# A change to a kernel

A Trainium2 kernel in raw Bass for eight cores. Each change is traced through the code before it is run; then its result is given, and at the end why.

## The inputs

From the reference program:

~~~python
D_MODEL = 1024
BATCH = 1
SEQ = 2048
DEPTH = 1
MIX_WIDTH = D_MODEL
HGRN_WIDTH = D_MODEL // 2
HGRN_EXPAND = 128
HGRN_HEADS = HGRN_WIDTH // HGRN_EXPAND
HGRN_DV = HGRN_WIDTH // HGRN_HEADS
HGRN_CHUNK = 64
FOX_WIDTH = MIX_WIDTH - HGRN_WIDTH
FOX_HEAD_DIM = 64
FOX_HEADS = FOX_WIDTH // FOX_HEAD_DIM
Q_BLOCK = 128
D_FF = 4 * D_MODEL
NORM_EPS = 1e-6
SPLIT_SIZES = (HGRN_WIDTH, HGRN_WIDTH, HGRN_WIDTH, HGRN_WIDTH,
               FOX_WIDTH, FOX_WIDTH, FOX_WIDTH, FOX_HEADS)
IN_COLS = sum(SPLIT_SIZES)
SPLIT_POINTS = tuple(int(v) for v in np.cumsum(SPLIT_SIZES)[:-1])
kernel_name = "hymba_hgrn2_fox_hybrid"
_drawn_inputs = setup_inputs
def setup_inputs(seed: int = 0) -> dict:
    key = jax.random.key(seed)
    ks = jax.random.split(key, 12)
    f32 = jnp.float32
    x = jax.random.normal(ks[0], (BATCH, SEQ, D_MODEL), f32)
    lower_bounds = 0.1 * jax.random.normal(ks[1], (DEPTH, HGRN_WIDTH), f32)
    norm1_w = 1.0 + 0.02 * jax.random.normal(ks[2], (DEPTH, D_MODEL), f32)
    w_in = jax.random.normal(ks[3], (DEPTH, D_MODEL, IN_COLS), f32) * D_MODEL ** -0.5
    fox_f_bias = jax.random.uniform(ks[4], (DEPTH, FOX_HEADS), f32, minval=0.0, maxval=3.0)
    q_norm_w = 1.0 + 0.02 * jax.random.normal(ks[5], (DEPTH, FOX_HEAD_DIM), f32)
    k_norm_w = 1.0 + 0.02 * jax.random.normal(ks[6], (DEPTH, FOX_HEAD_DIM), f32)
    hgrn_norm_w = 1.0 + 0.02 * jax.random.normal(ks[7], (DEPTH, HGRN_DV), f32)
    w_out = jax.random.normal(ks[8], (DEPTH, MIX_WIDTH, D_MODEL), f32) * MIX_WIDTH ** -0.5
    norm2_w = 1.0 + 0.02 * jax.random.normal(ks[9], (DEPTH, D_MODEL), f32)
    w_up = jax.random.normal(ks[10], (DEPTH, D_MODEL, D_FF), f32) * D_MODEL ** -0.5
    w_down = jax.random.normal(ks[11], (DEPTH, D_FF, D_MODEL), f32) * D_FF ** -0.5
    return {"x": x, "lower_bounds": lower_bounds, "norm1_w": norm1_w, "w_in": w_in,
            "fox_f_bias": fox_f_bias, "q_norm_w": q_norm_w, "k_norm_w": k_norm_w,
            "hgrn_norm_w": hgrn_norm_w, "w_out": w_out, "norm2_w": norm2_w,
            "w_up": w_up, "w_down": w_down}
def setup_inputs(seed=0):
    import zlib
    import numpy as np
    out = dict(_drawn_inputs(seed))
    spreads = {}
    factors = {'q_norm_w': 8.0, 'k_norm_w': 8.0, 'hgrn_norm_w': 6.681, 'norm2_w': 3.372}
    for name, (base, spread) in spreads.items():
        noise = np.random.default_rng([zlib.crc32(name.encode()), seed]).standard_normal(out[name].shape)
        drawn = base * np.exp(spread * noise) if base else spread * noise
        out[name] = __import__('jax').numpy.asarray(drawn.astype(out[name].dtype))
    for name, factor in factors.items():
        out[name] = (out[name] * factor).astype(out[name].dtype)
    return out
~~~

## The kernel

This version passes the check below. Parts that the changes do not touch are left out, as marked.

~~~python
from contextlib import ExitStack
import concourse.bass as bass
from concourse import mybir
F32 = mybir.dt.float32
F32R = mybir.dt.float32r
ALU = mybir.AluOpType
ACT = mybir.ActivationFunctionType
AX = mybir.AxisListType
CORES = 8
P = 128
BANK = 512
S = 2048
DM = 1024
DT = DM // P
TT = S // P
OWN = TT // CORES
EARLIER = TT - OWN
HH = 4
FH = 8
FD = 64
# ... lines 21 to 25 left out
LV = 7
# ... lines 27 to 31 left out
FC = DFF // BANK
# ... lines 33 to 45 left out
SLOT = [g % 2 if g <= HF else (g + 1) % 2 if g <= OUT1 else (2, 1, 0)[(g - UP[0]) % 3] for g in range(GROUPS)]
BEFORE = [max((b for b in range(g) if SLOT[b] == SLOT[g]), default=None) for g in range(GROUPS)]
LAST = TT - 2
JOBS = [(g, n) for g in (HQ, HG, FQ, HF0, FK, FV) for n in range(OWN)] + [(g, n) for n in range(OWN, LAST) for g in (FK, FV)]
JOBS += [(g, n) for g in (FK, FV) for n in range(LAST, TT)] + [(HI, n) for n in range(OWN)]
# ... lines 51 to 55 left out
VALUE_COLS = slice(0, BANK // 2), slice(BANK // 2, BANK + FH)
VALUE_BANKS = [(5, 6) if n in (1, TT - 1) else (1, 2) for n in range(TT)]
def accumulators(g, n):
    if g == FV:
        return VALUE_BANKS[n]
    return (FIRST_BANK[g] + n if n < OWN else 7 if n == TT - 1 else 0,)
# ... lines 62 to 67 stand in the diff
PIECES = len(ROWS)
BOTH = PARTS
ROW_AT = [0, S - (BETWEEN + 1) * P]
SMALL = {"lb": BANK, "qk_w": 2 * FD, "hgrn_w": P, "f_bias": FH, "ff": DT * FH, "pad": FH * TT}
SMALL_AT = {name: sum(list(SMALL.values())[:i]) for i, name in enumerate(SMALL)}
def three_pass(nc, out, l_hi, l_lo, r_hi, r_lo, first, last):
    nc.tensor.matmul(out, l_hi, r_hi, start=first, stop=False)
    nc.tensor.matmul(out, l_hi, r_lo, start=False, stop=False)
    return nc.tensor.matmul(out, l_lo, r_hi, start=False, stop=last)
def bcast(row, n):
    return bass.AP(tensor=row.tensor, offset=row.offset, ap=[[0, P], [1, n]])
class Arena:
    def __init__(self, nc, base):
        self.nc, self.next, self.places, self.next_late = nc, (base + 31) // 32 * 32, {}, LATE
    def late(self, name, shape, dt=F32):
        assert self.next_late == LATE or self.next <= LATE
        size = 4
        for n in shape[1:]:
            size *= n
        at, self.next_late = self.next_late, self.next_late + size
        return self.nc.alloc_sbuf_tensor_at(name, shape, dt, offset=at)
# ... lines 89 to 97 left out
class Shared:
    def __init__(self, nc, ctx):
        def sb(name, shape, dt=F32):
            return ctx.enter_context(nc.sbuf_tensor(name, shape, dt))
        def sem(name):
            return ctx.enter_context(nc.semaphore(name))
        self.ident, self.ident_r = sb("ident", [P, P]), sb("ident_r", [P, P], F32R)
        self.later, self.later_r = sb("later", [P, P]), sb("later_r", [P, P], F32R)
        self.ones = sb("ones", [P, P])
        self.carry_r = sb("carry_r", [P, P], F32R)
        self.beyond, self.beyond_r = sb("beyond", [P, P]), sb("beyond_r", [P, P], F32R)
        self.neg_half = sb("neg_half", [P, FH])
        self.eps_fd, self.eps_p, self.eps_dm = (sb(n, [P, cols]) for n, cols in (("eps_fd", FH), ("eps_p", HH), ("eps_dm", 1)))
        self.small, self.one_less = sb("small", [P, sum(SMALL.values())]), sb("one_less", [P, BANK])
        self.lb, self.hgrn_w, self.f_bias = (self.packed(n) for n in ("lb", "hgrn_w", "f_bias"))
        self.qk_w = self.packed("qk_w").rearrange("p (two e) -> p two e", two=2)
        self.ff = self.packed("ff").rearrange("p (d h) -> p d h", d=DT)
        self.pad = self.packed("pad")
        self.w1 = sb("w1", [P, DT])
        raw = sb("raw", [P, PAIRS, 2, BANK])
        self.raw = [raw[:, k] for k in range(PAIRS)]
        self.w_hi = [sb(f"w_hi{k}", [P, DT, cols], F32R) for k, cols in enumerate((BANK, BANK + FH))]
        self.w_lo = [sb(f"w_lo{k}", [P, DT, cols], F32R) for k, cols in enumerate((BANK, BANK + FH))]
        self.rstd = sb("rstd", [P, TT])
        self.g_own, self.v_own, self.fox = (sb(n, [P, OWN, BANK]) for n in ("g_own", "v_own", "fox"))
        self.within, self.q_decayed = sb("within", [P, HH, OWN, P]), sb("q_decayed", [P, HH, OWN * P])
        self.kv, self.decay = sb("kv", [P, HH, P]), sb("decay", [P, HH])
        self.s0, self.s1 = sb("s0", [P, HH, P]), sb("s1", [P, HH, P])
        self.banks = ctx.enter_context(nc.psum_tensor("banks", [P, 8, BANK], F32))
        self.w1_in, self.w1_ready = sem("w1_in"), sem("w1_ready")
        self.first_w_in, self.first_w_hi = sem("first_w_in"), sem("first_w_hi")
        self.raw_in = [sem(f"raw_in{k}") for k in range(SLOTS)]
        (self.w_hi_done, self.w_lo_done, self.acc_ready, self.f_ready, self.i_ready, self.o_ready, self.up_ready,
         self.down_ready, self.small_in, self.pool_made, self.dve_made, self.cum_stored, self.acc_free) = (sem(n) for n in (
             "w_hi_done", "w_lo_done", "acc_ready", "f_ready", "i_ready", "o_ready", "up_ready", "down_ready",
             "small_in", "pool_made", "dve_made", "cum_stored", "acc_free"))
        self.turn_stored, self.v_stored = ([sem(f"{n}_stored{k}") for k in range(2)] for n in ("turn", "v"))
# ... lines 135 to 185 left out
def cut_lo(nc, dve, c, g, pairs=range(PAIRS)):
    for k in pairs:
# ... lines 188 to 193 left out
        for j in range(2):
            d = 2 * k + j
            m = nc.vector.scalar_tensor_tensor(c.w_lo[SLOT[g]][:, d, 0:BANK], raw[:, j], c.w1[:, d:d + 1],
                                               c.w_hi[SLOT[g]][:, d, 0:BANK].bitcast(F32), ALU.mult, ALU.subtract)
        m.then_inc(c.w_lo_done, 1)
class Tiles:
    def __init__(self, nc, ctx, arena, x, x_own):
        def sem(name):
            return ctx.enter_context(nc.semaphore("x_" + name))
        self.nc, self.x, self.x_own = nc, x, x_own
        self.raw = arena.put("x_raw", [P, 2, DT, P])
        self.raw_own = arena.put("x_raw_own", [P, PAIRS, OWN, 2, P], over="x_raw")
        self.hi, self.lo = arena.put("x_hi", [P, 2, DT, P], F32R), arena.put("x_lo", [P, 2, DT, P], F32R)
        self.first_in, self.x_in = ([sem(f"{n}{k}") for k in range(count)] for n, count in (("first_in", PAIRS), ("in", 2)))
        self.hi_done, self.lo_done = (sem(n) for n in ("hi_done", "lo_done"))
# ... lines 209 to 238 left out
    def product(self, pe, c, out, g, m, first_use, ds=range(DT)):
        for d in ds:
# ... lines 241 to 243 left out
            if not first_use:
                last = three_pass(self.nc, out, x_hi, x_lo, w_hi, w_lo, d == 0, d == DT - 1)
# ... lines 246 to 252 left out
            if d % 2 == 1:
                c.wait_lo(pe, g, d // 2)
                for e in (d - 1, d):
                    last = self.nc.tensor.matmul(out, self.hi[:, m % 2, e, :], c.w_lo[SLOT[g]][:, e, 0:BANK], start=False,
                                                 stop=e == DT - 1)
        return last
    def product_halves(self, pe, c, outs, g, m, first_use, ds=range(DT)):
        for d in ds:
            self.wait_cut(pe, m, d, ds)
            if first_use and d % 2 == 0:
                c.wait_hi(pe, g, d // 2)
                c.wait_lo(pe, g, d // 2)
            for out, cols in zip(outs, VALUE_COLS):
                last = three_pass(self.nc, out, self.hi[:, m % 2, d, :], self.lo[:, m % 2, d, :], c.w_hi[SLOT[g]][:, d, cols],
                                  c.w_lo[SLOT[g]][:, d, cols], d == 0, d == DT - 1)
        return last
# ... lines 269 to 280 stand in the diff
        self.q_tok, self.f_tok = (arena.put("r_" + n, [P, OWN, BANK], over="r_e", skip=skip)
                                  for n, skip in (("q_tok", 0), ("f_tok", 4 * OWN * BANK)))
# ... lines 283 to 289 stand in the diff
             "mask_step", "blank", "kept", "turned", "turn_out", "lnf_done", "b_done", "eb_done", "d_done", "e_done", "ql_done",
             "k_done", "kl_done", "decay_done", "a_ready", "masked_done", "a_done", "kdt_ready", "kdt_done", "kv_ready", "kv_done"))
# ... lines 292 to 297 stand in the diff
        self.c.wait_lo(pool, RINGED, PAIRS - 1)
        self.nc.gpsimd.memset(self.ql[:], 0.0).then_inc(self.blank, 1)
        self.nc.gpsimd.memset(self.kl[:], 0.0).then_inc(self.blank, 1)
        pool.wait_ge(self.blank, 2)
    def masks(self, pool):
# ... lines 303 to 309 stand in the diff
                                    channel_multiplier=1).then_inc(self.mask_step, 1)
            step += 1
            pool.wait_ge(self.mask_step, step)
# ... lines 313 to 319 stand in the diff
        pool.wait_ge(self.kept, 1)
        nc.gpsimd.memset(self.keep[:].rearrange("p (n w) -> p n w", w=P)[:, :, 0:1], 0.0).then_inc(self.kept, 1)
    def turn_tokens(self, pe, j):
        src = (self.q_tok, self.f_tok)[j // OWN][:, j % OWN]
        pe.wait_ge(self.turn_out, j)
        for h in range(HH):
            m = self.nc.tensor.transpose(self.small_ps[:, h * P:(h + 1) * P], src[:, h * P:(h + 1) * P], self.c.ident[:])
        m.then_inc(self.turned, 1)
    def copy_turned(self, act, j):
        act.wait_ge(self.turned, j + 1)
        dst = (self.q, self.f)[j // OWN][:, :, OWN - 1 - j % OWN, :]
        self.nc.scalar.copy(dst, self.small_ps[:].rearrange("p (h t) -> p h t", h=HH)).then_inc(self.turn_out, 1)
    def act_logs(self, act, h):
        act.wait_ge(self.turn_out, 2 * OWN)
        act.wait_ge(self.b_done, h)
        self.nc.scalar.activation(self.lnf[:], self.flat(self.f, h), ACT.Ln).then_inc(self.lnf_done, 1)
    def act_exponents(self, act, h, levels):
        for lvl in levels:
            act.wait_ge(self.d_done, 8 * h + lvl + 1)
            if lvl < LV:
                ev = self.halves(self.e[:, lvl, :], lvl)
                self.nc.scalar.activation(ev[:, :, 1, :], ev[:, :, 1, :], ACT.Exp)
                self.nc.scalar.activation(ev[:, :, 0, :], ev[:, :, 0, :], ACT.Exp, scale=-1.0).then_inc(self.e_done, 1)
            else:
                self.nc.scalar.activation(self.e[:, LV, :], self.e[:, LV, :], ACT.Exp, scale=-1.0).then_inc(self.e_done, 1)
# ... lines 345 to 349 left out
    def act_key(self, act, h):
        act.wait_ge(self.kdt_ready, h + 1)
        self.nc.scalar.copy(self.kdt[:, h, :], self.small_ps[:, 0:P]).then_inc(self.kdt_done, 1)
    def dve_sums(self, dve, h):
        dve.wait_ge(self.lnf_done, h + 1)
        dve.wait_ge(self.eb_done, h)
        if h == 0:
            dve.wait_ge(self.kept, 2)
        self.nc.vector.tensor_tensor_scan(self.b[:], self.keep[:], self.lnf[:], 0.0, ALU.mult, ALU.add).then_inc(self.b_done, 1)
# ... lines 359 to 364 stand in the diff
        for lvl in levels:
            w2 = 128 >> lvl if lvl < LV else P
            bv = self.b[:].rearrange("p (n w) -> p n w", w=w2)
            at = w2 // 2 - 1 if lvl < LV else P - 1
            self.nc.vector.tensor_tensor(self.e[:, lvl, :].rearrange("p (n w) -> p n w", w=w2), bv,
                                         bv[:, :, at:at + 1].broadcast_to([P, self.WIDTH // w2, w2]), ALU.subtract).then_inc(self.d_done, 1)
    def dve_queries(self, dve, h, levels):
        if h == 0 and levels[0] == 0:
            dve.wait_ge(self.blank, 2)
# ... lines 374 to 380 stand in the diff
                dst, src, by = self.c.q_decayed[:, h, :], self.flat(self.q, h), self.eb[:]
# ... lines 382 to 396 stand in the diff
    def pool_keys(self, pool, h, levels):
        pool.wait_ge(self.k_done, h + 1)
        for lvl in levels:
            pool.wait_ge(self.e_done, 8 * h + lvl + 1)
            if lvl < LV:
                pool.wait_ge(self.a_ready, OWN * h)
                dst, src, by = (self.halves(ap, lvl)[:, :, 0, :] for ap in (self.kl[:, lvl, :], self.k[:], self.e[:, lvl, :]))
            else:
                pool.wait_ge(self.kdt_ready, h)
                dst, src, by = self.kd[:], self.k[:], self.e[:, LV, :]
            self.nc.gpsimd.tensor_tensor(dst, src, by, ALU.mult).then_inc(self.kl_done, 1)
    def pe_levels(self, pe, h, chunk):
        n, t = OWN * h + chunk, slice(chunk * P, (chunk + 1) * P)
        pe.wait_ge(self.ql_done, 8 * h + 8)
# ... lines 411 to 418 stand in the diff
    def pe_states(self, pe):
        pe.wait_ge(self.kdt_done, HH)
        for h in range(HH):
            head = slice(h * P, (h + 1) * P)
            m = self.nc.tensor.matmul(self.small_ps[:, head], self.kdt[:, h, :], self.c.v_own[:, OWN - 1, head], start=True, stop=True)
        m.then_inc(self.kv_ready, 1)
class HeadKeys:
    def __init__(self, nc, ctx, arena, q_in, k_in):
        self.q_in, self.k_in = q_in, k_in
        self.kst, self.q = arena.put("kst", [P, S], F32R), arena.put("q", [P, 2, OWN * P], F32R)
        self.kst_loaded, self.q_loaded = ctx.enter_context(nc.semaphore("kst_loaded")), ctx.enter_context(nc.semaphore("q_loaded"))
    def load_queries(self, sp, h):
        pair, dims = h // 2, slice(h % 2 * FD, (h % 2 + 1) * FD)
        src = self.q_in.rearrange("(part pair) p t -> pair p part t", part=2)[pair][dims]
        for half in range(2):
            sp.dma_start(self.q[half * FD:(half + 1) * FD].bitcast(F32), src).then_inc(self.q_loaded, 16)
# ... lines 435 to 438 left out
                         self.k_in[part * FH // 2 + pair][dims, cols]).then_inc(self.kst_loaded, 16)
def first_pass(nc, c, ctx, block, tiles, arena, head_keys, inp, q_out, k_out, v_out, cum_out):
    def sb(name, shape, dt=F32):
        return arena.put("p_" + name, shape, dt)
    def sem(name):
# ... lines 444 to 456 stand in the diff
    v_stage, cb_t = sb("v_stage", [P, 2, BANK]), sb("cb_t", [P, P])
    sig = sb("sig", [P, OWN, BANK])
    work, normed, turned, qss, qrs = (arena.late("p_" + n, shape, dt) for n, shape, dt in (
        ("work", [P, BANK], F32), ("normed", [P, 2, BANK], F32), ("turned", [P, 2, FH, P], F32R),
        ("qss", [P, FH], F32), ("qrs", [P, FH], F32)))
    ff_hi, ff_ready, lb_step, lb_act = (sem(n) for n in ("ff_hi", "ff_ready", "lb_step", "lb_act"))
    x_squared, ss_step, rstd_done = (sem(n) for n in ("x_squared", "ss_step", "rstd_done"))
    x_tok_in = [sem(f"x_tok_in{k}") for k in range(OWN + 1)]
    squared, sig_done, f_step, weighed, head_sums, head_rstd, normed_done, turn_hi = (sem(n) for n in (
        "squared_heads", "sig_done", "f_step", "weighed", "head_sums", "head_rstd", "normed_done", "turn_hi"))
    turn_ready, turn_out, g_step, gate_read = (sem(n) for n in ("turn_ready", "turn_out", "g_step", "gate_read"))
    gl_dve, gl_act, gl_pe = (sem(n) for n in ("gl_dve", "gl_act", "gl_pe"))
# ... lines 469 to 472 left out
    def part_of(n):
        h, part = divmod(n - OWN, 3)
        return (h, part) if h < HH else (None, None)
    @block.sync
    def _(sp):
# ... lines 478 to 514 left out
        for n in range(OWN, LAST):
# ... lines 516 to 520 left out
        store_turn(TURNS + LAST - 1)
        tiles.load(sp, TT + 1)
        sp.wait_ge(within.a_done, OWN * HH)
# ... lines 524 to 528 left out
        store_turn(TURNS + LAST)
        tiles.load(sp, SECOND)
        load_group(sp, c, inp["weights"], HF, (2, 3))
        store_v(LAST)
# ... lines 533 to 538 left out
    def _(pool):
        def constants():
            made = c.pool_made
            nc.gpsimd.memset(c.ident[:], 0.0).then_inc(made, 1)
            nc.gpsimd.memset(c.later[:], 1.0).then_inc(made, 1)
            nc.gpsimd.memset(c.beyond[:], 0.0).then_inc(made, 1)
            nc.gpsimd.memset(c.ones[:], 1.0).then_inc(made, 1)
# ... lines 546 to 549 left out
            nc.gpsimd.memset(keep[:], 1.0).then_inc(made, 1)
            pool.wait_ge(made, 9)
            nc.gpsimd.affine_select(out=c.ident[:], in_=c.ident[:], compare_op=ALU.not_equal, fill=1.0, base=0,
# ... lines 553 to 557 left out
            nc.gpsimd.memset(keep[:, :, 0:1], 0.0).then_inc(made, 1)
            pool.wait_ge(made, 13)
        def token_rstd(n):
            pool.wait_ge(x_squared, n + 1)
            nc.gpsimd.tensor_tensor(ss[:, n:n + 1], ss[:, n:n + 1], c.eps_dm[:], ALU.add).then_inc(ss_step, 1)
            pool.wait_ge(ss_step, n + 1)
            nc.gpsimd.tensor_tensor(c.rstd[:, n:n + 1], ss[:, n:n + 1], c.neg_half[:, 0:1], ALU.pow).then_inc(rstd_done, 1)
        def rstd_of_heads(g, n):
            i = norm_index(g, n)
            pool.wait_ge(head_sums, i + 1)
            pool.wait_ge(normed_done, i)
            nc.gpsimd.tensor_tensor(qrs[:], qss[:], c.eps_fd[:], ALU.add).then_inc(head_rstd, 1)
            pool.wait_ge(head_rstd, 3 * i + 1)
            nc.gpsimd.tensor_tensor(qrs[:], qrs[:], c.neg_half[:], ALU.pow).then_inc(head_rstd, 1)
            pool.wait_ge(head_rstd, 3 * i + 2)
            nc.gpsimd.tensor_tensor(qrs[:], qrs[:], c.rstd[:, n:n + 1].broadcast_to([P, FH]), ALU.mult).then_inc(head_rstd, 1)
        constants()
        for n in range(OWN):
            token_rstd(n)
        within.keeps(pool)
        for n in range(OWN):
            rstd_of_heads(FQ, n)
        rstd_of_heads(FK, 0)
        within.blank_levels(pool)
        rstd_of_heads(FK, 1)
        token_rstd(OWN)
        for n in range(OWN, TT):
            h, part = part_of(n)
            if part in (0, 1):
                within.pool_keys(pool, h, (within.FIRST, within.SECOND)[part])
            rstd_of_heads(FK, n)
            if n + 1 < TT:
                token_rstd(n + 1)
            if n == OWN + 1:
                within.masks(pool)
    @block.scalar
    def _(act):
        def square_x(n):
            tok = x_tok_1 if n == 1 else x_tok
            act.wait_ge(x_tok_in[min(n, OWN)], 16 * max(1, n - OWN + 1))
            nc.scalar.activation(tok[:], tok[:], ACT.Square, accum_out=ss[:, n:n + 1]).then_inc(x_squared, 1)
        def square_heads(g, n):
            act.wait_ge(rstd_done, n + 1)
            act.wait_ge(c.acc_ready, JOB[(g, n)] + 1)
# ... lines 602 to 608 left out
        def sigmoid(g, n, dst, done, count):
            act.wait_ge(rstd_done, n + 1)
            act.wait_ge(c.acc_ready, JOB[(g, n)] + 1)
            nc.scalar.activation(dst, acc[JOB[(g, n)]], ACT.Sigmoid, scale=c.rstd[:, n:n + 1]).then_inc(done, 1)
# ... lines 613 to 637 left out
        within.copy_turned(act, 0)
# ... lines 639 to 642 left out
        within.copy_turned(act, 1)
# ... lines 644 to 646 left out
        for n in range(OWN):
            act.wait_ge(c.acc_free, JOB[(HF0, n)])
            sigmoid(HF0, n, within.f_tok[:, n], c.acc_free, n)
# ... lines 650 to 657 left out
        within.copy_turned(act, OWN)
        within.copy_turned(act, OWN + 1)
        within.act_logs(act, 0)
# ... lines 661 to 687 left out
        act.wait_ge(gl_pe, 2)
        nc.scalar.copy(cb_t[:], misc[:, P:2 * P]).then_inc(gl_act, 1)
    @block.vector
    def _(dve):
# ... lines 692 to 696 left out
        def recurrence_query(n):
            nc.vector.tensor_scalar(within.q_tok[:, n], bank(HQ, n), c.rstd[:, n:n + 1], float(P) ** -0.5, ALU.mult,
                                    ALU.mult).then_inc(c.acc_free, 1)
        def output_gate(n):
            src = bank(HG, n)
            dve.wait_ge(sig_done, n + 1)
            nc.vector.scalar_tensor_tensor(c.g_own[:, n], src, c.rstd[:, n:n + 1], sig[:, n], ALU.mult, ALU.mult).then_inc(c.acc_free, 1)
            dve.wait_ge(c.acc_free, JOB[(HG, n)] + 1 + 1)
            by_head = c.g_own[:, n].rearrange("p (h e) -> p h e", h=HH)
            nc.vector.tensor_tensor(by_head, by_head, c.hgrn_w[:].unsqueeze(1).broadcast_to([P, HH, P]), ALU.mult).then_inc(g_step, 1)
        def forget(n):
            dst = within.f_tok[:, n]
            dve.wait_ge(c.acc_free, JOB[(HF0, n)] + 1)
            nc.vector.tensor_tensor(dst, dst, c.one_less[:], ALU.mult).then_inc(f_step, 1)
            dve.wait_ge(f_step, 2 * n + 1)
            nc.vector.tensor_tensor(dst, dst, c.lb[:], ALU.add).then_inc(f_step, 1)
        def inputs(n):
            nc.vector.tensor_scalar(c.v_own[:, n], bank(HI, n), c.rstd[:, n:n + 1], None, ALU.mult).then_inc(c.acc_free, 1)
        def weigh_heads(g, n):
            i, w = norm_index(g, n), int(g == FK)
            src = bank(g, n)
# ... lines 718 to 720 left out
            nc.vector.tensor_tensor(heads(normed[:, i % 2]), heads(src), c.qk_w[:, w:w + 1, :].broadcast_to([P, FH, FD]),
                                    ALU.mult).then_inc(c.acc_free, 1)
        def sum_squares(g, n):
# ... lines 724 to 726 left out
            nc.vector.tensor_reduce(qss[:], heads(work[:]), AX.X, ALU.add).then_inc(head_sums, 1)
        def norm_heads(g, n):
# ... lines 729 to 731 left out
            nc.vector.tensor_tensor(heads(normed[:, i % 2]), heads(normed[:, i % 2]), qrs[:].unsqueeze(2).broadcast_to([P, FH, FD]),
                                    ALU.mult).then_inc(normed_done, 1)
# ... lines 734 to 737 left out
        def value(n):
# ... lines 739 to 741 left out
            nc.vector.tensor_scalar(gate[:, :, PLACE[n]], c.banks[:, second, BANK // 2:BANK // 2 + FH], c.rstd[:, n:n + 1], None, ALU.mult).then_inc(gate_read, 1)
            if n >= 2:
                dve.wait_ge(c.v_stored[n % 2], 16 * (n // 2))
            nc.vector.tensor_scalar(v_stage[:, n % 2].rearrange("p (two e) -> p two e", two=2),
                                    c.banks[:, first:second + 1, 0:BANK // 2], c.rstd[:, n:n + 1], None,
                                    ALU.mult).then_inc(c.acc_free, 1)
        def gate_biased():
            dve.wait_ge(gate_read, TT)
            nc.vector.tensor_tensor(gate[:], gate[:], c.f_bias[:].unsqueeze(2).broadcast_to([P, FH, TT]), ALU.add).then_inc(gl_dve, 1)
        def gate_sums():
# ... lines 752 to 756 left out
            flat = [ap[:].rearrange("p h n -> p (h n)") for ap in (sums_in, keep, gate)]
            nc.vector.tensor_tensor_scan(flat[0], flat[1], flat[2], 0.0, ALU.mult, ALU.add).then_inc(gl_dve, 1)
            dve.wait_ge(gl_dve, 4)
            nc.vector.tensor_tensor(sums_ex[:], sums_in[:], gate[:], ALU.subtract).then_inc(gl_dve, 1)
        def gate_padded():
            dve.wait_ge(gl_pe, 1)
            nc.vector.tensor_tensor(cb[:], c.pad, misc[:, 0:P], ALU.subtract).then_inc(gl_dve, 1)
# ... lines 764 to 766 left out
        def lower_bounds_left():
            dve.wait_ge(lb_step, 2)
            nc.vector.tensor_tensor(c.one_less[:], c.one_less[:], c.lb[:], ALU.mult).then_inc(lb_step, 1)
# ... lines 770 to 772 left out
            nc.vector.tensor_scalar(c.one_less[:], c.lb[:], -1.0, 1.0, ALU.mult, ALU.add).then_inc(lb_step, 1)
            dve.wait_ge(lb_step, 5)
        dve.wait_ge(c.w1_in, 16)
        nc.vector.tensor_scalar(c.w1[:], c.w1[:], float(DM) ** 0.5, None, ALU.mult).then_inc(c.w1_ready, 1)
# ... lines 777 to 782 left out
        for dst, src in ((c.ident_r, c.ident), (c.later_r, c.later), (c.beyond_r, c.beyond)):
            nc.vector.tensor_copy(dst[:], src[:]).then_inc(c.dve_made, 1)
        nc.vector.tensor_copy(c.carry_r[:], c.later[:]).then_inc(c.dve_made, 1)
        dve.wait_ge(c.dve_made, 4)
        nc.vector.tensor_copy(c.carry_r[0:1, :], c.ones[0:1, :]).then_inc(c.dve_made, 1)
        cut_lo(nc, dve, c, FQ)
        dve.wait_ge(c.small_in, 16)
        nc.vector.tensor_scalar(c.qk_w[:, 0, :], c.qk_w[:, 0, :], -1.0, None, ALU.mult).then_inc(c.dve_made, 1)
        nc.vector.tensor_scalar(c.qk_w[:, 1, :], c.qk_w[:, 1, :], float(FD) ** 0.5, None, ALU.mult).then_inc(c.dve_made, 1)
        nc.vector.tensor_scalar(c.hgrn_w[:], c.hgrn_w[:], float(P) ** 0.5, None, ALU.mult).then_inc(c.dve_made, 1)
        nc.vector.tensor_tensor(c.one_less[:], c.lb[:], c.lb[:], ALU.subtract).then_inc(lb_step, 1)
        nc.vector.tensor_tensor(c.ff, c.ff, c.w1[:].unsqueeze(2).broadcast_to([P, DT, FH]), ALU.mult).then_inc(c.dve_made, 1)
# ... lines 795 to 831 left out
        for n in range(OWN, TT):
            h, part = part_of(n)
            if part == 0:
                within.dve_sums(dve, h)
            if part in (0, 1):
                within.dve_differences(dve, h, (within.FIRST, within.SECOND)[part])
# ... lines 838 to 841 left out
            if part in (0, 1):
                within.dve_queries(dve, h, (within.FIRST, within.SECOND)[part])
            done = (h, 0) if part == 2 else ((n - OWN) // 3 - 1, 1) if n >= OWN + 3 and (n - OWN) % 3 == 0 else None
            if done:
                within.dve_masked(dve, *done)
# ... lines 847 to 850 left out
            if done:
                within.dve_within(dve, *done)
            if n < LAST:
# ... lines 854 to 856 left out
        value(LAST)
        low_turn(TURNS + TT - 1)
        value(TT - 1)
        gate_biased()
        tiles.cut_lo(dve, TT + 1)
        gate_sums()
        cut_lo(nc, dve, c, HF, (0,))
        inputs(0)
# ... lines 865 to 870 stand in the diff
        within.dve_states(dve)
    @block.tensor
    def _(pe):
        def job(g, n, ds=range(DT)):
            j = JOB[(g, n)]
            if ds[0] == 0 and LEFT[j] is not None:
                pe.wait_ge(c.acc_free, LEFT[j] + 1)
            if g == FV:
                m = tiles.product_halves(pe, c, [c.banks[:, bank, 0:cols.stop - cols.start] for bank, cols in zip(VALUE_BANKS[n], VALUE_COLS)],
# ... lines 880 to 884 left out
        def turn(r):
            pe.wait_ge(normed_done, r + 1)
            if r >= 2:
                pe.wait_ge(turn_out, r - 1)
            for pair in range(PAIRS):
                at = slice(pair * P, (pair + 1) * P)
                m = nc.tensor.transpose(turn_ps[:, r % 2, at], normed[:, r % 2, at], c.ident[:])
            m.then_inc(turn_ready, 1)
        def gate_products():
# ... lines 894 to 899 stand in the diff
        for g, k in PAIR_ORDER[:PAIRS * (FK + 1)]:
            for n in range(OWN):
                job(g, n, range(2 * k, 2 * k + 2))
            if (g, k) == (FQ, 2):
                pe.wait_ge(c.pool_made, 13)
                pe.wait_ge(c.acc_free, JOB[(HQ, 0)] + 1)
                within.turn_tokens(pe, 0)
            elif (g, k) == (HF0, 1):
                pe.wait_ge(c.acc_free, JOB[(HQ, 1)] + 1)
                within.turn_tokens(pe, 1)
# ... lines 910 to 918 left out
        within.turn_tokens(pe, OWN)
        job(FV, 1, range(DT // 2, DT))
        pe.wait_ge(f_step, 4)
        within.turn_tokens(pe, OWN + 1)
        for n in range(OWN, LAST):
# ... lines 924 to 926 left out
            if part == 2:
                within.pe_levels(pe, h, 0)
                within.pe_key(pe, h)
            job(FV, n)
            if part == 2:
                within.pe_levels(pe, h, 1)
        for n in range(LAST, TT):
            if n == TT - 1:
                pe.wait_ge(within.kdt_done, HH)
            job(FK, n)
            turn(TURNS + n - 1)
        job(FV, LAST)
        pe.wait_ge(within.masked_done, OWN * HH)
# ... lines 940 to 947 left out
        tiles.product(pe, c, c.banks[:, 0], HF, SECOND, True, range(DT // 4))
        pe.wait_ge(gl_dve, 6)
        nc.tensor.transpose(misc[:, P:2 * P], cb[:], c.ident[:]).then_inc(gl_pe, 1)
        tiles.product(pe, c, c.banks[:, 0], HF, SECOND, True, range(DT // 4, DT // 2))
        pe.wait_ge(c.acc_free, len(JOBS))
        within.pe_states(pe)
ST_RING = 3
STEPS = 2 * FH
MIXES = [[(t, d) for d in (4, 5, 6)] for t in (0, 1)] + [[(t, d) for d in range(4)] for t in (1, 0)] + [[(0, 7), (1, 7)]]
# ... lines 957 to 962 left out
def second_pass(nc, c, ctx, block, tiles, arena, head_keys, inp, v_in, cum_in, out):
    def sb(name, shape, dt=F32, over=None, skip=0):
        return arena.put("a_" + name, shape, dt, over=over and "a_" + over, skip=skip)
    def sem(name):
        return ctx.enter_context(nc.semaphore("a_" + name))
# ... lines 968 to 971 left out
    kst, q, kst_loaded, q_loaded = head_keys.kst, head_keys.q, head_keys.kst_loaded, head_keys.q_loaded
# ... lines 973 to 997 left out
    sig_done, f_step, f_done, key_done, ln_done, lnf_hi_done, lnf_lo_done, e_ready, e_done, kd_done, state_done, v_done = (
        sem(n) for n in ("sig_done", "f_step", "f_done", "key_done", "ln_done", "lnf_hi_done", "lnf_lo_done", "e_ready",
                         "e_done", "kd_done", "state_done", "v_done"))
    (cb_loaded, v_loaded, v_hi, v_cut, s_ready, scored, p_ready, t_ready, t_hi, t_lo, pv_done, o_copied,
     fold_ready, folded, recip_done, fin) = (sem(n) for n in (
         "cb_loaded", "v_loaded", "v_hi", "v_cut", "s_ready", "scored", "p_ready", "t_ready",
         "t_hi", "t_lo", "pv_done", "o_copied", "fold_ready", "folded", "recip_done", "fin"))
    first_done, carried, total_ready, total_read, newer_read = (sem(n) for n in (
        "first_done", "carried", "total_ready", "total_read", "newer_read"))
    (s0_done, s1_done, rec_ready, rec_squared, rec_summed, rec_root, mixed, mt_ready, mt_hi_done, mt_lo_done, x_in, w2_in, added,
     weighed, squared, rstd_step, h_ready, ht_hi_done, ht_lo_done, relu_done, sq_done, u_hi_done, u_lo_done, down_last, out_ready,
     out_stored) = (sem(n) for n in (
# ... lines 1010 to 1026 left out
    def _(sp):
# ... lines 1028 to 1031 left out
        def load_values(pair):
            if pair >= 1:
                sp.wait_ge(v_cut, 2 * pair)
            src = v_in[:, :, 2 * FD * pair:2 * FD * (pair + 1)].rearrange("t p (two e) -> p t two e", two=2)
            sp.dma_start(v_raw[:], src).then_inc(v_loaded, 16)
# ... lines 1037 to 1068 left out
    def _(pool):
# ... lines 1070 to 1077 left out
        def decayed_key(s):
            if 0 <= s < EARLIER:
                pool.wait_ge(e_done, s + 1)
                pool.wait_ge(key_done, s + 1)
                nc.gpsimd.tensor_tensor(kd[:], key[:, s % 2], kd[:], ALU.mult).then_inc(kd_done, 1)
# ... lines 1083 to 1086 left out
        def head_roots(i):
            pool.wait_ge(rec_summed, i + 1)
            nc.gpsimd.tensor_tensor(rec_rstd[:, i], rec_ss[:, i], c.eps_p[:], ALU.add).then_inc(rec_root, 1)
            pool.wait_ge(rec_root, 2 * i + 1)
            nc.gpsimd.tensor_tensor(rec_rstd[:, i], rec_rstd[:, i], c.neg_half[:, 0:HH], ALU.pow).then_inc(rec_root, 1)
# ... lines 1092 to 1105 left out
    def _(act):
# ... lines 1107 to 1124 left out
        def total_of_between():
            act.wait_ge(total_ready, 1)
            nc.scalar.activation(between[:], e_ps[:, 0:HH], ACT.Exp).then_inc(total_read, 1)
# ... lines 1128 to 1151 left out
        def high_mix(j):
            act.wait_ge(mt_ready, j + 1)
            act.wait_ge(c.i_ready, EARLIER)
            src = ring("mix", 0, j)[:, 0:len(MIXES[j]) * P].rearrange("p (n t) -> p n t", t=P)
            nc.scalar.copy(mix_block(mt_hi, j), src).then_inc(mt_hi_done, 1)
# ... lines 1157 to 1256 left out
    def _(dve):
        def forget(s):
            if s < EARLIER:
                dve.wait_ge(sig_done, s + 1)
                nc.vector.tensor_tensor(f[:], f[:], c.one_less[:], ALU.mult).then_inc(f_step, 1)
                dve.wait_ge(f_step, s + 1)
                nc.vector.tensor_tensor(f[:], f[:], c.lb[:], ALU.add).then_inc(f_done, 1)
# ... lines 1264 to 1266 left out
                nc.vector.tensor_scalar(key[:, s % 2], f[:], -1.0, 1.0, ALU.mult, ALU.add).then_inc(key_done, 1)
        def inputs(s):
            if s < EARLIER:
# ... lines 1270 to 1272 left out
                nc.vector.tensor_scalar(v[:, s % 2], acc[1][:], c.rstd[:, OWN + s:OWN + s + 1], None, ALU.mult).then_inc(v_done, 1)
# ... lines 1274 to 1294 left out
        def finish(h):
# ... lines 1296 to 1299 left out
            dst = c.fox[:, :, h * FD:(h + 1) * FD]
            nc.vector.tensor_copy(dst, two[:, :, 0]).then_inc(folded, 1)
            dve.wait_ge(folded, 2 * h + 1)
            nc.vector.tensor_tensor(dst, dst, two[:, :, 1], ALU.add).then_inc(folded, 1)
            dve.wait_ge(recip_done, h + 1)
            dve.wait_ge(folded, 2 * h + 2)
            nc.vector.tensor_tensor(dst, dst, recip[:, h, :].unsqueeze(2).broadcast_to([P, OWN, FD]), ALU.mult).then_inc(fin, 1)
        def low_mix(j):
            dve.wait_ge(mt_hi_done, j + 1)
            src = ring("mix", 0, j)[:, 0:len(MIXES[j]) * P].rearrange("p (n t) -> p n t", t=P)
            nc.vector.tensor_tensor(mix_block(mt_lo, j), src, mix_block(mt_hi, j).bitcast(F32), ALU.subtract).then_inc(mt_lo_done, 1)
# ... lines 1311 to 1314 left out
        def carry_total(s):
            if 1 <= s < EARLIER:
# ... lines 1317 to 1319 left out
                if s == BETWEEN:
                    nc.vector.tensor_tensor(so_far, e_ps[0:1, :], so_far, ALU.add).then_inc(carried, 1)
                else:
                    dve.wait_ge(ln_done, s + 1)
                    nc.vector.tensor_tensor(lnf[0:1, :], e_ps[0:1, :], so_far, ALU.add).then_inc(carried, 1)
        def newer_state():
            dve.wait_ge(s0_done, 1)
            for h in range(HH):
                nc.vector.scalar_tensor_tensor(c.kv[:, h, :], c.s0[:, h, :], c.decay[:, h:h + 1], c.kv[:, h, :], ALU.mult,
                                               ALU.add).then_inc(s1_done, 1)
            dve.wait_ge(s1_done, HH)
            dve.wait_ge(total_read, 1)
            for h in range(HH):
                nc.vector.scalar_tensor_tensor(c.s1[:, h, :], c.kv[:, h, :], between[:, h:h + 1], c.s1[:, h, :], ALU.mult,
                                               ALU.add).then_inc(s1_done, 1)
        def sum_heads(i):
            dve.wait_ge(rec_squared, i + 1)
            nc.vector.tensor_reduce(rec_ss[:, i], junk[:].rearrange("p (h e) -> p h e", h=HH), AX.X, ALU.add).then_inc(rec_summed, 1)
        def gated(i):
# ... lines 1339 to 1341 left out
            for h in range(HH):
                head = slice(h * P, (h + 1) * P)
                nc.vector.scalar_tensor_tensor(mix[:, t, head], rec_ps[t][:, head], rec_rstd[:, i, h:h + 1], c.g_own[:, t, head],
                                               ALU.mult, ALU.mult).then_inc(mixed, 1)
        def add(j):
# ... lines 1347 to 1349 left out
            nc.vector.tensor_tensor(y[:, t, cols(k)], x[:, t, cols(k)], out_ps[t, k][:], ALU.add).then_inc(added, 1)
            dve.wait_ge(added, j + 1)
            dve.wait_ge(w2_in, 16)
            nc.vector.tensor_tensor(yw[:, t, cols(k)], y[:, t, cols(k)], w2[:, cols(k)], ALU.mult).then_inc(weighed, 1)
# ... lines 1354 to 1359 left out
        def roots():
            dve.wait_ge(squared, len(QUARTERS))
            nc.vector.tensor_tensor(rstd_sq[:], ss[:, :, 0], ss[:, :, 1], ALU.add).then_inc(rstd_step, 1)
            dve.wait_ge(rstd_step, 1)
            nc.vector.tensor_scalar(rstd_sq[:], rstd_sq[:], 1.0 / DM, EPS, ALU.mult, ALU.add).then_inc(rstd_step, 1)
            dve.wait_ge(rstd_step, 2)
            nc.vector.reciprocal(rstd_sq[:], rstd_sq[:]).then_inc(rstd_step, 1)
        def hidden(b):
            dve.wait_ge(relu_done, b + 1)
            nc.vector.tensor_tensor(relu[:, b % 2, :], relu[:, b % 2, :], relu[:, b % 2, :], ALU.mult).then_inc(sq_done, 1)
# ... lines 1370 to 1456 left out
        for j, (t, k) in enumerate(QUARTERS):
            dve.wait_ge(down_last, j + 1)
            nc.vector.scalar_tensor_tensor(y[:, t, cols(k)], out_ps[t, k][:], rstd_sq[:, t:t + 1], y[:, t, cols(k)], ALU.mult,
                                           ALU.add).then_inc(out_ready, 1)
    @block.tensor
    def _(pe):
# ... lines 1463 to 1552 left out
        def recurrence(i):
# ... lines 1554 to 1557 left out
            else:
                pe.wait_ge(s1_done, 2 * HH)
# ... lines 1560 to 1566 left out
        def turn_mix(j):
            bank_free(("mix", 0, j))
            if 2 <= j < 4:
                pe.wait_ge(mixed, HH * (j - 1))
            else:
                pe.wait_ge(fin, 6 if j < 2 else FH)
            for i, (t, d) in enumerate(MIXES[j]):
                src = mix[:, t, d * P:(d + 1) * P] if d < HH else c.fox[:, t, (d - HH) * P:(d - HH + 1) * P]
                m = nc.tensor.transpose(ring("mix", 0, j)[:, i * P:(i + 1) * P], src, c.ident[:])
            m.then_inc(mt_ready, 1)
        def project(t, k, *ds):
            g = OUT0 + k
            if ds[0] == HH:
                if k == 0:
                    pe.wait_ge(v_done if t else sig_done, EARLIER)
                else:
                    pe.wait_ge(mixed, HH * (OWN - t))
# ... lines 1584 to 1618 left out
        def down(f_group):
            g = DOWN[f_group]
            last = f_group == FC - 1
# ... lines 1622 to 1733 left out
def build(nc, inp, out):
    with ExitStack() as ctx:
# ... lines 1736 to 1740 left out
        arena = Arena(nc, nc.sbuf_base)
# ... lines 1742 to 1746 left out
        arena.next = after_tiles
        first_pass(nc, c, ctx, block, tiles, arena, head_keys, inp, q, k, v, cum.rearrange("h (n t) -> (h n) t", t=P))
        arena.next = after_keys
# ... lines 1750 to 1764 left out
def kernel(x, lower_bounds, norm1_w, w_in, fox_f_bias, q_norm_w, k_norm_w, hgrn_norm_w, w_out, norm2_w, w_up, w_down):
# ... lines 1766 to 1778 left out
    for core in range(CORES):
        newest = core + CORES
# ... lines 1781 to 1801 left out
~~~

## The check

Each version is built for the chip and then run in the instruction-level simulator with its race detector on. The run must end, and the outputs must be finite and agree with the reference within bounds. A version can fail by a data race, a semaphore race, a deadlock, NaN or inf, wrong values, a read of memory that it has not written, or a refusal by the build. The simulator fills memory that was never written with NaN and refuses most reads of bytes that still belong to an earlier tile.

## Change 1, to the kernel above

~~~diff
--- before.py
+++ after.py
@@ -62,6 +62,7 @@
 ACC = [accumulators(g, n) for g, n in JOBS]
 LEFT = [max((i for i in range(j) if set(ACC[i]) & set(ACC[j])), default=None) for j in range(len(JOBS))]
 PARTS = S // BANK
+LAST_AT = 2 * P
 WARMING = 24
 PLACE = [0, BETWEEN + 1, *range(1, BETWEEN + 1), *range(BETWEEN + 2, TT)]
 ROWS = [(0, part) for part in range(PARTS)] + [(1, part) for part in range(PARTS // 2, PARTS)]
@@ -269,12 +270,15 @@
 class WithinOwn:
     WIDTH = OWN * P
     FIRST, SECOND = range(4), range(4, LV + 1)
-    def __init__(self, nc, c, ctx, arena, level_ps, small_ps, kdt):
+    MASKED = range(1, LV)
+    def __init__(self, nc, c, ctx, arena, level_ps, small_ps, last_ps, kdt):
         def sem(name):
             return ctx.enter_context(nc.semaphore("r_" + name))
         def sb(name, shape):
             return arena.put("r_" + name, shape)
-        self.nc, self.c, self.level_ps, self.small_ps, self.kdt = nc, c, level_ps, small_ps, kdt
+        self.nc, self.c, self.level_ps, self.small_ps, self.last_ps, self.kdt = nc, c, level_ps, small_ps, last_ps, kdt
+        self.last = sb("last", [P, HH, OWN])
+        self.last_done, self.last_ready = sem("last_done"), sem("last_ready")
         self.q, self.f = sb("q", [P, HH, OWN, P]), sb("f", [P, HH, OWN, P])
         self.lnf, self.b, self.eb, self.k, self.kd = (sb(n, [P, self.WIDTH]) for n in ("lnf", "b", "eb", "k", "kd"))
         self.e, self.ql, self.kl = (sb(n, [P, levels, self.WIDTH]) for n, levels in (("e", LV + 1), ("ql", LV), ("kl", LV)))
@@ -283,7 +287,7 @@
         spare = arena.put("r_spare", [P, EXTRA, 2, BANK], over="r_ql")
         assert 4 * EXTRA * 2 * BANK <= 2 * 4 * LV * self.WIDTH
         c.raw += [spare[:, k] for k in range(EXTRA)]
-        self.keep, self.mask, self.masked = sb("keep", [P, self.WIDTH]), sb("mask", [P, LV + 1, P]), sb("masked", [P, LV + 1, P])
+        self.keep, self.mask, self.masked = sb("keep", [P, self.WIDTH]), sb("mask", [P, LV, P]), sb("masked", [P, LV, P])
         (self.mask_step, self.blank, self.kept, self.turned, self.turn_out, self.lnf_done, self.b_done, self.eb_done, self.d_done, self.e_done,
          self.ql_done, self.k_done, self.kl_done, self.decay_done, self.a_ready, self.masked_done, self.a_done, self.kdt_ready,
          self.kdt_done, self.kv_ready, self.kv_done) = (sem(n) for n in (
@@ -292,6 +296,9 @@
     def halves(self, ap, lvl):
         w = 64 >> lvl
         return ap.rearrange("p (n two w) -> p n two w", two=2, w=w)
+    def from_middle(self, ap, lvl):
+        w = 64 >> lvl
+        return ap.rearrange("p (n w) -> p n w", w=2 * w)[:, :, w - 1:2 * w]
     def flat(self, ap, h):
         return ap[:, h].rearrange("p c t -> p (c t)")
     def blank_levels(self, pool):
@@ -303,7 +310,7 @@
         nc, step = self.nc, 1
         nc.gpsimd.memset(self.mask[:], 1.0).then_inc(self.mask_step, 1)
         pool.wait_ge(self.mask_step, 1)
-        for lvl in range(1, LV):
+        for lvl in self.MASKED:
             w2 = 128 >> lvl
             m = self.mask[:, lvl, :].rearrange("p (n w) -> p n w", w=w2)
             nc.gpsimd.affine_select(out=m, in_=m, compare_op=ALU.is_ge, fill=0.0, base=0, pattern=[[-w2, P // w2], [0, w2]],
@@ -313,7 +320,6 @@
             nc.gpsimd.affine_select(out=m, in_=m, compare_op=ALU.is_ge, fill=0.0, base=w2 - 1, pattern=[[w2, P // w2], [0, w2]],
                                     channel_multiplier=-1).then_inc(self.mask_step, 1)
             step += 1
-        nc.gpsimd.tensor_copy(self.mask[:, LV, :], self.c.ident[:]).then_inc(self.mask_step, 1)
     def keeps(self, pool):
         nc = self.nc
         nc.gpsimd.memset(self.keep[:], 1.0).then_inc(self.kept, 1)
@@ -359,6 +365,8 @@
         dve.wait_ge(self.kl_done, 8 * h)
         dve.wait_ge(self.a_ready, OWN * h)
         self.nc.vector.tensor_scalar(self.k[:], self.flat(self.f, h), -1.0, 1.0, ALU.mult, ALU.add).then_inc(self.k_done, 1)
+        dve.wait_ge(self.k_done, h + 1)
+        self.dve_last_product(h)
         dve.wait_ge(self.b_done, h + 1)
     def dve_differences(self, dve, h, levels):
         dve.wait_ge(self.ql_done, 8 * h)
@@ -374,7 +382,7 @@
         for lvl in levels:
             if lvl < LV:
                 dve.wait_ge(self.e_done, 8 * h + lvl + 1)
-                dst, src, by = (self.halves(ap, lvl)[:, :, 1, :] for ap in (self.ql[:, lvl, :], self.flat(self.q, h), self.e[:, lvl, :]))
+                dst, src, by = (self.from_middle(ap, lvl) for ap in (self.ql[:, lvl, :], self.flat(self.q, h), self.e[:, lvl, :]))
             else:
                 dve.wait_ge(self.eb_done, h + 1)
                 self.nc.vector.tensor_copy(self.c.decay[:, h:h + 1], self.eb[:, P - 1:P]).then_inc(self.decay_done, 1)
@@ -382,15 +390,24 @@
             self.nc.vector.tensor_tensor(dst, src, by, ALU.mult).then_inc(self.ql_done, 1)
     def dve_masked(self, dve, h, chunk):
         n = OWN * h + chunk
-        dve.wait_ge(self.mask_step, 2 * LV)
+        dve.wait_ge(self.mask_step, 1 + 2 * len(self.MASKED))
         dve.wait_ge(self.a_ready, n + 1)
         dve.wait_ge(self.a_done, n)
-        self.nc.vector.tensor_tensor(self.masked[:], self.level_ps[:], self.mask[:], ALU.mult).then_inc(self.masked_done, 1)
+        self.nc.vector.tensor_tensor(self.masked[:], self.level_ps[:, 0:LV], self.mask[:], ALU.mult).then_inc(self.masked_done, 1)
     def dve_within(self, dve, h, chunk):
         n = OWN * h + chunk
         dve.wait_ge(self.masked_done, n + 1)
         self.nc.vector.tensor_reduce(self.c.within[:, h, chunk, :], self.masked[:].rearrange("p l t -> p t l"), AX.X,
                                      ALU.add).then_inc(self.a_done, 1)
+    def dve_last_product(self, h):
+        newest = (ap.rearrange("p (c t) -> p c t", t=P)[:, :, P - 1] for ap in (self.k[:], self.flat(self.q, h)))
+        self.nc.vector.tensor_tensor(self.last[:, h], *newest, ALU.mult).then_inc(self.last_done, 1)
+    def dve_last(self, dve):
+        dve.wait_ge(self.last_ready, 1)
+        dve.wait_ge(self.a_done, OWN * HH)
+        dst = self.c.within[:, :, :, P - 1]
+        self.nc.vector.scalar_tensor_tensor(dst, self.last_ps.rearrange("p (h c) -> p h c", h=HH), self.c.ident[:, P - 1:P], dst,
+                                            ALU.mult, ALU.add)
     def dve_states(self, dve):
         dve.wait_ge(self.kv_ready, 1)
         self.nc.vector.tensor_copy(self.c.kv[:].rearrange("p h e -> p (h e)"), self.small_ps[:]).then_inc(self.kv_done, 1)
@@ -411,8 +428,12 @@
         pe.wait_ge(self.kl_done, 8 * h + 8)
         pe.wait_ge(self.masked_done, n)
         for lvl in range(LV):
-            self.nc.tensor.matmul(self.level_ps[:, lvl, :], self.kl[:, lvl, t], self.ql[:, lvl, t], start=True, stop=True)
-        self.nc.tensor.matmul(self.level_ps[:, LV, :], self.k[:, t], self.q[:, h, chunk, :], start=True, stop=True).then_inc(self.a_ready, 1)
+            m = self.nc.tensor.matmul(self.level_ps[:, lvl, :], self.kl[:, lvl, t], self.ql[:, lvl, t], start=True, stop=True)
+        m.then_inc(self.a_ready, 1)
+    def pe_last(self, pe):
+        pe.wait_ge(self.last_done, HH)
+        self.nc.tensor.matmul(self.last_ps, self.c.ones[:], self.last[:].rearrange("p h c -> p (h c)"), start=True,
+                              stop=True).then_inc(self.last_ready, 1)
     def pe_key(self, pe, h):
         pe.wait_ge(self.kdt_done, h)
         self.nc.tensor.transpose(self.small_ps[:, 0:P], self.kd[:, 0:P], self.c.ident[:]).then_inc(self.kdt_ready, 1)
@@ -444,13 +465,13 @@
         return ctx.enter_context(nc.semaphore("p_" + name))
     level_ps, small_ps = c.banks[:, 5:7].rearrange("p b (l t) -> p (b l) t", t=P), c.banks[:, 7]
     kdt = arena.late("p_kdt", [P, HH, P])
-    within = WithinOwn(nc, c, ctx, arena, level_ps, small_ps, kdt)
+    misc = c.banks[:, VALUE_BANKS[LAST][1]]
+    within = WithinOwn(nc, c, ctx, arena, level_ps, small_ps, misc[:, LAST_AT:LAST_AT + HH * OWN], kdt)
     ff_hi_at, ff_lo_at = (w[SLOT[FV]][:, :, BANK:BANK + FH] for w in (c.w_hi, c.w_lo))
     x_tok, ss = sb("x_tok", [P, DM]), sb("ss", [P, TT])
     x_tok_1 = arena.put("p_x_tok_1", [P, DM], over="r_f_tok")
     acc = [c.banks[:, banks[0]] for banks in ACC]
     turn_ps = c.banks[:, 3:5]
-    misc = c.banks[:, VALUE_BANKS[LAST][1]]
     gate, soft, sums_in, sums_ex = (sb(n, [P, FH, TT]) for n in ("gate", "soft", "sums_in", "sums_ex"))
     keep = sb("keep", [P, FH, TT])
     cb = sb("cb", [P, P])
@@ -865,6 +886,7 @@
         cut_lo(nc, dve, c, HF, (1,))
         tiles.cut_lo(dve, SECOND)
         gate_padded()
+        within.dve_last(dve)
         cut_lo(nc, dve, c, HF, (2,))
         inputs(1)
         cut_lo(nc, dve, c, HF, (3,))
@@ -894,6 +916,7 @@
             pe.wait_ge(gl_dve, 5)
             nc.tensor.matmul(misc[:, 0:P], c.later[:], gate[:].rearrange("p h n -> p (h n)"), start=True, stop=False)
             nc.tensor.matmul(misc[:, 0:P], c.ones[:], sums_ex[:].rearrange("p h n -> p (h n)"), start=False, stop=True).then_inc(gl_pe, 1)
+            within.pe_last(pe)
         pe.wait_ge(c.pool_made, 4)
         for _ in range(WARMING):
             nc.tensor.matmul(turn_ps[:, 0, 0:P], c.ones[:], c.ones[:], start=True, stop=True)
~~~

### Trace

1. The diff, hunk by hunk.
 - `LAST_AT = 2 * P`, a column offset of 256 in a PSUM bank.
 - `WithinOwn` gains `MASKED = range(1, LV)`, `last_ps`, an SBUF tensor `last` [P, 4, 2], and the semaphores `last_done` and `last_ready`. `mask` and `masked` shrink from 8 to 7 levels.
 - `from_middle` returns columns w-1 to 2w-1 of each block of 2w.
 - `masks` drops the identity mask of level 7.
 - `dve_sums` adds a wait on `k_done` and then `dve_last_product`.
 - `dve_queries` writes `ql` through `from_middle` instead of `halves(...)[:, :, 1, :]`.
 - `dve_masked` reads `level_ps[:, 0:LV]` and waits for a new `mask_step` count.
 - `dve_last_product`, `dve_last` and `pe_last` are new.
 - `pe_levels` drops the eighth matmul.
 - `misc` moves up, and its columns 256 to 263 become `last_ps`.
 - `dve_last` is called after `gate_padded`, and `pe_last` at the end of `gate_products`.

2. Mask count. The memset gives 1. Levels 1 to 6 each give two increments, 12 in all, total 13. The new wait is `1 + 2 * len(self.MASKED)` = 1 + 12 = 13. The old wait was 2 * 7 = 14 with the identity copy. The count closes.

3. `a_ready`. The loop over `range(LV)` leaves `m` as the level 6 matmul, and `m.then_inc(self.a_ready, 1)` gives one increment per chunk as before. The Trainium skill, on TensorE, states that matmuls complete in program order, so levels 0 to 5 are in PSUM at that increment. Slot 7 of `level_ps` is no longer written, and no changed line reads it.

4. `last`. `dve_last_product(h)` reads `k` after `dve.wait_ge(self.k_done, h + 1)`. It reads `q` after `lnf_done >= h + 1`, and `act_logs` sends that only after `turn_out >= 2 * OWN`, so all four turned tiles are present. It writes `last[:, h]`, two values per partition, for column 127 of each chunk. Four heads give `last_done` = 4 = HH, which is what `pe_last` waits for. The ones matmul, [P, P] by [P, 8], gives every partition the sum over the feature dimension.

5. `dve_last`. The PSUM view is [P, 4, 2] and `dst = within[:, :, :, 127]` is [P, 4, 2]. The scalar is `ident[:, 127:128]`, 1 only on partition 127. There is one tensor input from PSUM and one from SBUF, within the limit of one PSUM tensor input. `a_done >= 8` orders it after all reduces into `within`. It adds q·k to (key 127, query 127) for each head and chunk. That is the diagonal entry of the last query.

6. Does the query at w-1 have a proper factor in `e`? `dve_differences` subtracts `bv[:, :, at:at + 1]` with at = w2 // 2 - 1 = w - 1, so e is b - b[w-1] = 0 there. ACT then applies Exp with scale -1, giving 1. That is the second of the two activations and carries `e_done`, for which `dve_queries` waits. So `ql[w-1] = q[w-1] * 1`, from written bytes. The slice holds w + 1 columns: 65 at level 0, 2 at level 6. All stay inside their block. The diagonal factor is right.

7. Which diagonals does this supply? Level 6 (w = 1) gives t = 0, 2, 4, ...; level 5 (w = 2) gives t mod 4 = 1; level 4 gives t mod 8 = 3; level 0 gives t = 63. Each t below 127 is the middle of exactly one level, and t = 127 comes from `dve_last`. The diagonal is supplied once.

8. What else does the middle column meet? The matmul is `kl[:, lvl, t]` against `ql[:, lvl, t]`, with keys as rows. `pool_keys` still writes the entire first half, `self.halves(ap, lvl)[:, :, 0, :]`, keys 0 to w-1 of the block. Thus query w-1 at this level receives keys 0 to w-1, not only key w-1. Does a mask remove keys 0 to w-2?
 - The two `affine_select` calls keep p - w2*n >= 0 and w2*n + w2 - 1 - p >= 0. Both have step 0 over the column inside the block. They test only that the key lies in the query's block.
 - Level 0 is all ones from the memset.
 - So no mask removes them.

9. Are those pairs already counted? Take block 0 to 3.
 - Level 6, block 0 to 1: key 0, queries 0 and 1. The pair (0, 1) gives q1·k0·exp(b1 - b0), since e at query 1 is exp(b1 - b0) and at key 0 is 1.
 - Level 5, block 0 to 3: keys 0 and 1, queries 1, 2, 3. The pair (0, 1) gives q1·k0·exp(-(b0 - b1)), the same number.
 - `dve_within` adds all seven levels with `ALU.add`, so (0, 1) is doubled.
 - Middle trip, query 7 (level 3, w = 8): level 3 gives keys 0 to 7. Level 4 (w = 4) already gives 0 to 3, level 5 gives 4 and 5, level 6 gives 6. All seven earlier keys are doubled.
 - Query 63: level 0 gives keys 0 to 63, while levels 1 to 6 already give 0 to 62.
 - Query 127 is no middle column and stays right. Even queries have one key in their level 6 half and stay right.
 Every odd query below 127 in each chunk has a causal weight of 2 on earlier keys.

10. Is the error small? For t mod 4 = 1 the doubled key is the adjacent one. The decay is one forget gate, a sigmoid of a roughly unit-scale projection mixed with the lower bound, so about one half. The extra term is of the order of the diagonal term. The head norm cannot cancel a changed mixture of value rows, and `hgrn_norm_w` is scaled by 6.681 before the output projection. About half the rows change materially, with finite values.

11. Bank 2, as `VALUE_BANKS[14][1]` = 2. After the matmul carrying `gl_pe` 1, PE issues `pe_last` into columns 256 to 263 of that bank, while `gate_padded` waits only for `gl_pe >= 1` and reads columns 0 to 127. Likewise PE transposes into `misc[:, P:2 * P]` once `gl_dve >= 6`, the increment of `gate_padded`, and DVE next reads `last_ps` in `dve_last`. Its waits, `last_ready` and `a_done`, do not follow the transpose. The Trainium skill, on PSUM, states that two engines on one bank and quadrant at once collide even at different columns. Bytes are disjoint. Whether the accesses overlap depends on timing: the first pair may also be ordered through `inputs(0)`, whose place relative to `gate_products` on PE is in omitted lines. This is a real exposure but a possible one.

12. Accumulate bits. `pe_last` has `start=True` and clears the bits of bank 2 after the two-matmul group has ended, and the later transpose accumulates on nothing. No sum is lost.

13. Weighing. Waits and counts close, so no hang is visible. The double count of steps 8 and 9 holds on every schedule. The bank exposure of step 11 would come first if the two accesses meet or the detector orders by bank, but it is only possible. The forecast is a completed run with finite, wrong recurrence values on the odd queries.

Verdict before the run: it gives wrong values (chance of passing: 3 in 100).

### Result

The version failed with a data race.

~~~text
RaceCondition: Single-core race (core 0)
READ(r_last_57) without proper synchronization with prior op WRITE(kst_53) that updates kst_loaded to 16, but this READ only waited on kst_loaded >= 0. The prior op is SDMA packets on HWDGE queue of SP (qSPDynamicHW) engines 0,1,2,3,4,5,6,7,8,9,10,11,12,13,14,15 (#97 on engine 0).
Prior Instruction I-276 :  SP DMACopy wait:S[turn_stored1]>=128 out=[dt.float32@kst_53_set:[[2048, 64], [1, 1792]]] in=[dt.float32@keys_set:[[2048, 64], [1, 1792]]] queue=qSPDynamicHW mode=Copy oob_is_err=True cce_op=AluOpType.bypass single_packet=False ant_dge_precooked=False  update:S[kst_loaded]+=16
Current Instruction I-3689 :  PE Matmult wait:S[r_last_done]>=4 out=[dt.float32@banks_set+1280:[[4096, 128], [1, 8]]] in=[dt.float32@r_last_57_set:[[8, 128], [1, 8]], dt.float32@ones_set:[[128, 128], [1, 128]]] start_tensor_calc=True stop_tensor_calc=True tile_size=(128, 128) tile_position=(0, 0)  update:S[r_last_ready]++1
~~~

## Why change 1 failed

Another version passed the same check. Against the failing version (the hunks that bear on the fault; 6 others are left out):

~~~diff
--- before.py
+++ after.py
@@ -271,13 +271,12 @@
     WIDTH = OWN * P
     FIRST, SECOND = range(4), range(4, LV + 1)
     MASKED = range(1, LV)
-    def __init__(self, nc, c, ctx, arena, level_ps, small_ps, last_ps, kdt):
+    def __init__(self, nc, c, ctx, arena, level_ps, small_ps, last_ps, kdt, last):
         def sem(name):
             return ctx.enter_context(nc.semaphore("r_" + name))
         def sb(name, shape):
             return arena.put("r_" + name, shape)
-        self.nc, self.c, self.level_ps, self.small_ps, self.last_ps, self.kdt = nc, c, level_ps, small_ps, last_ps, kdt
-        self.last = sb("last", [P, HH, OWN])
+        self.nc, self.c, self.level_ps, self.small_ps, self.last_ps, self.kdt, self.last = nc, c, level_ps, small_ps, last_ps, kdt, last
         self.last_done, self.last_ready = sem("last_done"), sem("last_ready")
         self.q, self.f = sb("q", [P, HH, OWN, P]), sb("f", [P, HH, OWN, P])
         self.lnf, self.b, self.eb, self.k, self.kd = (sb(n, [P, self.WIDTH]) for n in ("lnf", "b", "eb", "k", "kd"))
@@ -466,7 +469,8 @@
     level_ps, small_ps = c.banks[:, 5:7].rearrange("p b (l t) -> p (b l) t", t=P), c.banks[:, 7]
     kdt = arena.late("p_kdt", [P, HH, P])
     misc = c.banks[:, VALUE_BANKS[LAST][1]]
-    within = WithinOwn(nc, c, ctx, arena, level_ps, small_ps, misc[:, LAST_AT:LAST_AT + HH * OWN], kdt)
+    within = WithinOwn(nc, c, ctx, arena, level_ps, small_ps, misc[:, LAST_AT:LAST_AT + HH * OWN], kdt,
+                       arena.late("p_last", [P, HH, OWN]))
     ff_hi_at, ff_lo_at = (w[SLOT[FV]][:, :, BANK:BANK + FH] for w in (c.w_hi, c.w_lo))
     x_tok, ss = sb("x_tok", [P, DM]), sb("ss", [P, TT])
     x_tok_1 = arena.put("p_x_tok_1", [P, DM], over="r_f_tok")
~~~

The message names the pair: an SP DMA writing `kst` and the PE matmul reading `last`. They share bytes. `HeadKeys` puts `kst` ([P, S], 8192 bytes per partition), then `build` sets `arena.next = after_tiles` for `first_pass`, whose buffers therefore lie over it (likely from `kst`'s first byte; those lines are left out).

In the passing kernel the first `put` calls of `WithinOwn` are `q` and `f`, 4096 bytes each, together exactly 8192. Their readers are finished once `a_done` reaches 8, for which SP waits (`sp.wait_ge(within.a_done, OWN * HH)`), likely before this load.

The change puts the 32-byte `last` in front of `q`. Its only reader, `pe_last`, runs after `gl_dve >= 5` and waits only for `last_done`. Neither `a_done` nor any other printed wait orders it before the DMA, which writes 1792 columns (7168 bytes) on 64 partitions starting at `kst`'s offset 0. The message reports no synchronization between the DMA's write and the read. For the products to survive, the read has to be ordered before the DMA; waiting for `kst_loaded` would only read key data.

The repair drops `self.last = sb(...)` and passes `arena.late("p_last", [P, HH, OWN])`, beside `p_kdt`. That removes the overlap, a cure. A chip could be harmed too: nothing in the printed code keeps key data from replacing the products before PE sums them.

The trace in hindsight. Step 4 went wrong. It checked who writes `last` and stopped: "It writes `last[:, h]`, two values per partition". That the bytes stay `last`'s until `pe_last` was assumed. Step 1 listed the tensor without its address. The printed `arena.next = after_tiles` before `first_pass`, `HeadKeys` putting `kst`, and SP's wait on `a_done` show an overlay released at the end of the level work, while `pe_last` reads later.

Step 9 found a real double count (not run to a value check) but overstated it. Only earlier keys in the middle query's own half block are doubled: query 5 doubles key 4 alone, not keys 0 to 3. The passing version met the value bounds, so it likely lacks this fault; the hunk that would show how is not printed.

Step 11's bank exposure was not reported in this run, and the printed hunks do not show how the passing version orders those accesses. Step 13 ranked wrong values first although the race is met at the read itself.

To carry over. When a change adds a buffer to an arena that is rewound over another buffer, compare its last reader with the wait that releases the bytes to the overlaying DMA, especially if the new buffer is put first and read later than its neighbours.
